# A change to a kernel

A Trainium2 kernel in raw Bass. Each change is traced through the code before it is run; then its result is given, and at the end why.

## The inputs

From the reference program:

~~~python
D_MODEL = 1024
BATCH = 1
SEQ = 256
DEPTH = 2
N_HEADS = 8
N_KV_HEADS = 2
HEAD_DIM = 64
ATTN_WIDTH = N_HEADS * HEAD_DIM
KV_WIDTH = N_KV_HEADS * HEAD_DIM
WINDOW = 128
BLOCK = 128
ROPE_DIM = HEAD_DIM // 4
ROPE_THETA = 500000.0
CONV_WIDTH = D_MODEL - ATTN_WIDTH
CONV_K = 3
MIX_WIDTH = ATTN_WIDTH + CONV_WIDTH
IN_WIDTH = ATTN_WIDTH + 2 * KV_WIDTH + 3 * CONV_WIDTH
SPLITS = (ATTN_WIDTH, ATTN_WIDTH + KV_WIDTH, ATTN_WIDTH + 2 * KV_WIDTH,
          ATTN_WIDTH + 2 * KV_WIDTH + CONV_WIDTH, ATTN_WIDTH + 2 * KV_WIDTH + 2 * CONV_WIDTH)
N_EXPERT_GROUPS = 4
EXPERTS_PER_GROUP = 8
N_EXPERTS = N_EXPERT_GROUPS * EXPERTS_PER_GROUP
TOP_K = 2
D_EXPERT = 512
MOE_BLOCK = 256
EPS = 1e-6
NEG_INF = -1e30
HEAD_DIM_2 = 128
ATTN_WIDTH_2 = N_HEADS * HEAD_DIM_2
IDX_HEADS = 16
IDX_DIM = 64
TOPK_MAX = 256
Q_BLOCK = 128
D_RNN = 1408
RNN_BLOCKS = 16
RNN_BLOCK_DIM = D_RNN // RNN_BLOCKS
CONV_WIDTH_2 = 4
LRU_C = 8.0
ROPE_THETA_2 = 10000.0
NORM_EPS = 1e-6
def setup_inputs(seed=0):
    out = dict(first_inputs(seed))
    for name, value in second_inputs(seed + 1).items():
        if name != "x":
            out[name + "_2"] = value
    return out
def setup_inputs(seed=0):
    import zlib
    import numpy as np
    out = dict(_drawn_inputs(seed))
    spreads = {}
    factors = {'attn_sink': 8.0,
     'norm_conv_out': 3.192,
     'b_router_group': 6.436,
     'b_router_expert': 4.127,
     'norm_g_2': 2.76,
     'conv_b_2': 3.291,
     'b_rg_2': 8.0,
     'b_ig_2': 8.0,
     'final_g_2': 2.78}
    for name, (base, spread) in spreads.items():
        noise = np.random.default_rng([zlib.crc32(name.encode()), seed]).standard_normal(out[name].shape)
        drawn = base * np.exp(spread * noise) if base else spread * noise
        out[name] = __import__('jax').numpy.asarray(drawn.astype(out[name].dtype))
    for name, factor in factors.items():
        out[name] = (out[name] * factor).astype(out[name].dtype)
    return out
~~~

## The kernel

This version passes the check below. Parts that the changes do not touch are left out, as marked.

~~~python
from contextlib import ExitStack
import numpy as np
import concourse.bass as bass
from concourse import mybir
F32 = mybir.dt.float32
F32R = mybir.dt.float32r
I32 = mybir.dt.int32
ALU = mybir.AluOpType
ACT = mybir.ActivationFunctionType
AX = mybir.AxisListType
P = 128
SEQ = 256
NT = SEQ // P
D = 1024
KD = D // P
# ... lines 16 to 24 left out
CW = D - QW
ROT1 = 8
GROUPS = 4
PER_GROUP = 8
NE = GROUPS * PER_GROUP
DE = 512
FE = DE // P
SLOTS = 64
ROUNDS = SEQ // SLOTS
ROUTER_W = GROUPS + NE
HD2 = 128
IH = 16
ID = 64
TOPK = min(256, SEQ // 4)
RNN = 1408
RT = RNN // P
# ... lines 41 to 49 left out
MB2 = MA2 + D
# ... lines 51 to 120 left out
class Steps:
# ... lines 122 to 134 left out
    def settle(self):
        if self.last is not None:
            self.eng.wait_ge(*self.last)
def program(nc, x_in, cols_in, rows_in, rope1_in, gains_in, router_in, w_in, w_out, w_gate, w_up, w_down,
            positions, w_in2, w_lru, w_oa, w_or, w_o, out):
    with ExitStack() as ctx:
        def sem(name):
            return ctx.enter_context(nc.semaphore(name))
        ring = ctx.enter_context(nc.sbuf_tensor("ring", [P, RING2, SLOT_F], F32))
        x = ctx.enter_context(nc.sbuf_tensor("x", [P, NT, D], F32))
        h = ctx.enter_context(nc.sbuf_tensor("h", [P, NT, D], F32))
# ... lines 146 to 150 left out
        zeros = ctx.enter_context(nc.sbuf_tensor("zeros", [P, P], F32))
        before = ctx.enter_context(nc.sbuf_tensor("before", [P, P], F32))
        iota_i = ctx.enter_context(nc.sbuf_tensor("iota_i", [P, SLOTS], I32))
        iota_f = ctx.enter_context(nc.sbuf_tensor("iota_f", [P, SLOTS], F32))
        cols = ctx.enter_context(nc.sbuf_tensor("cols", [P, DEPTH, NCOLS], F32))
        rows = ctx.enter_context(nc.sbuf_tensor("rows", [P, DEPTH * (ROUTER_W + HEADS) + INV2], F32))
        gain = ctx.enter_context(nc.sbuf_tensor("gain", [P, D], F32))
# ... lines 158 to 171 left out
        with nc.sbuf_tensor("work", [P, WORK], F32) as work:
            pass
        top = {}
        def carve(phase, *shape):
            n = int(np.prod(shape))
            at = top.get(phase, 0)
            top[phase] = at + n
            assert top[phase] <= WORK, (phase, top[phase])
            v = work[:, at:at + n]
            if len(shape) == 2:
                v = v.rearrange("p (a b) -> p a b", a=shape[0])
            if len(shape) == 3:
                v = v.rearrange("p (a b c) -> p a b c", a=shape[0], b=shape[1])
            return v
        window = carve("keep1", NT, SEQ)
        cos1 = carve("keep1", NROPE1)
        sin1 = carve("keep1", NROPE1)
        w_router = carve("keep1", KD, ROUTER_W)
        router_gain = carve("keep1", KD)
        top["mix1"] = top["moe"] = top["keep1"]
        qkv = carve("mix1", NT, QW + 2 * KVW)
        kswap = carve("mix1", NT, KVW)
        rt1 = carve("mix1", 4, NROPE1)
        qT1 = carve("mix1", HEADS // 2, SEQ)
        kT1 = carve("mix1", 2, SEQ)
        gb = carve("mix1", 4, SEQ)
        gc = carve("mix1", 4, SEQ)
        cu = carve("mix1", 4, SEQ + 2)
        yc = carve("mix1", 4, SEQ)
        yc_t = carve("mix1", SEQ)
        yT = carve("mix1", KD, SEQ)
        sq = carve("mix1", KD, SEQ)
        s1 = carve("mix1", 2, NT, SEQ)
        pT1 = carve("mix1", 2, NT, SEQ)
        xg = carve("moe", KD, 2 * SLOTS)
        pick = carve("moe", 2, NT, 2 * SLOTS)
        pair_gates = carve("moe", 2, NT, 2)
        hid = carve("moe", DE)
        hidT = carve("moe", FE * P)
# ... lines 211 to 216 stand in the diff
        y_hi, y_lo = y[:, 0], y[:, 1]
        extra = work[:, WORK - EXTRA * SLOT_F:].rearrange("p (a b) -> p a b", a=EXTRA)
        assert top["moe"] <= WORK - EXTRA * SLOT_F
        gain_second = work[:, 0:D]
        assert top["keep1"] >= D
        def gathered(half):
            return xg[:, half * KD // 2:(half + 1) * KD // 2].rearrange("p a b -> p (a b)")
        xr = carve("b2", RT, SEQ + TAPS2 - 1)
        top["b2"] += -top["b2"] % 8
        at_xc = top["b2"]
        xc = carve("b2", RT, SEQ)
        ra = carve("b2", RT, SEQ)
        at_ui = top["b2"]
        ui = carve("b2", RT, SEQ)
        qT = carve("b2", HEADS, SEQ)
        at_kT = top["b2"]
        kT = carve("b2", HEADS, SEQ)
        roped_at = top["b2"]
        roped = carve("b2", 4, 512)
        bias2 = carve("b2", 3 * P)
        iw = carve("b2", NT, IH)
        top["idx"] = roped_at
        relu = carve("idx", 2, 512)
        wk = carve("idx", 2, 3 * P)
        top["att"] = 0
        s2 = carve("att", 2, 3 * P)
        pT2 = carve("att", 2, 3 * P)
        assert top["att"] <= RT * (SEQ + 3)
# ... lines 245 to 252 left out
        def over_work(*parts):
            got, over = [], 0
            with ExitStack() as once:
                for name, at, *shape in parts:
                    if at > over:
                        once.enter_context(nc.sbuf_tensor(f"below_{name}", [P, at - over], F32))
                    got.append(once.enter_context(nc.sbuf_tensor(name, [P, *shape], F32R)))
                    over = at + int(np.prod(shape))
            return got
# ... lines 262 to 268 stand in the diff
        stream = ctx.enter_context(nc.sbuf_tensor("stream", [P, KD, 2, SEQ], F32R))
        hT_hi, hT_lo = stream[:, :, 0], stream[:, :, 1]
        w_hi = ctx.enter_context(nc.sbuf_tensor("w_hi", [P, CHUNKS, 512], F32R))
        w_lo = ctx.enter_context(nc.sbuf_tensor("w_lo", [P, CHUNKS, 512], F32R))
        banks = [ctx.enter_context(nc.psum_tensor(f"bank{b}", [P, 512], F32)) for b in range(BANKS)]
        psum_full = [sem(f"psum_full_{b}") for b in range(BANKS)]
        psum_read = [sem(f"psum_read_{b}") for b in range(BANKS)]
        x_loaded = [sem(f"x_loaded_{t}") for t in range(NT)]
        rope1_loaded = sem("rope1_loaded")
# ... lines 278 to 298 left out
        assign_ready = sem("assign_ready")
        trips_ready = sem("trips_ready")
        q_first_half = sem("q_first_half")
        angles_ready = sem("angles_ready")
        tables2_ready = sem("tables2_ready")
        lam_in = sem("lam_in")
        lam_exp = sem("lam_exp")
        decay_ready = sem("decay_ready")
        out_stored = sem("out_stored")
# ... lines 308 to 314 stand in the diff
        hT_lo_ready = sem("hT_lo_ready")
        chunk_hi = sem("chunk_hi")
        chunk_lo = sem("chunk_lo")
        chunk_used = sem("chunk_used")
        conv2_done = sem("conv2_done")
        tanh_ready = sem("tanh_ready")
        tanh_used = sem("tanh_used")
        root_ready = sem("root_ready")
        hidden_ready = sem("hidden_ready")
# ... lines 324 to 361 left out
        B2_PIECES = ([("in", Q2, 512), ("in", Q2 + 512, 512), ("in", K2, 512), ("in", K2 + 512, 512)]
# ... lines 363 to 368 left out
                     + [(kind, c0 + c, 256) for c in range(0, D, 256) for kind, c0 in (("in", MB2), ("or", 0))]
                     + [(kind, c0 + c, 256) for c in range(0, D, 256) for kind, c0 in (("in", MA2), ("oa", 0))]
# ... lines 371 to 409 left out
        MARKED0 = [sum(chunks_of(z) - (SPLIT[z][1] is not None) for z in range(q)) for q in range(len(SPLIT) + 1)]
        def chunk(layer, q, c):
            return layer * CHUNK0[-1] + CHUNK0[q] + c
        def chunk_left(eng, g):
# ... lines 414 to 416 left out
            if tile is not None and c == chunks_of(q) - 1:
# ... lines 418 to 436 left out
        def _(sp):
            for t in range(NT):
                sp.dma_start(x[:, t], x_in[t * P:(t + 1) * P]).then_inc(x_loaded[t], 16)
            for dst, src in ((rows[:], rows_in), (cols[:], cols_in), (pos_i[:], positions)):
                sp.dma_start(dst, src).then_inc(consts_loaded, 16)
            def left_by_experts(layer, slot):
                m = piece_last(TURN - MOE_RING + slot)
                sp.wait_ge(moe[layer][f"full{4 + m % 4}"], last_turn * PER_BANK + (m // 4 + 1))
# ... lines 445 to 457 left out
            def expert_piece(layer, e0, n):
                p, idx, slot = n // PER_PAIR, n % PER_PAIR, n % MOE_RING
                e = e0 + (2 * p + (idx % 2 if idx >= 4 else idx // 2))
                if idx >= 4:
                    src = w_down[layer].rearrange("e (p k) n -> e p k n", p=P)
                    dst = piece(slot, FE, D)
                else:
                    src = (w_gate if idx % 2 == 0 else w_up)[layer].rearrange("e (p k) n -> e p k n", p=P)
                    dst = piece(slot, KD, DE)
                sp.dma_start(dst, src[e]).then_inc(w_loaded[f"moe{layer}"][slot], 16)
            def experts(layer):
                for n in range(TURN):
# ... lines 470 to 474 left out
                    else:
                        m = piece_last(n - MOE_RING)
                        sp.wait_ge(moe[layer][f"full{4 + m % 4}"], m // 4 + 1)
                    expert_piece(layer, 0, n)
                sp.wait_ge(trips_ready, layer + 1)
                last = sp.value_load(trips_i[0:1, 1:2], min_val=GROUPS - 1, max_val=GROUPS * ROUNDS - 1)
                with sp.Fori(0, last) as i:
                    g = ((i + 1) % GROUPS) * PER_GROUP
                    for n in range(TURN):
                        m = piece_last((n - MOE_RING) % TURN)
                        sp.wait_ge(moe[layer][f"full{4 + m % 4}"],
# ... lines 486 to 492 left out
            for layer in range(DEPTH):
                for j, (kind, c0, n) in enumerate(B2_PIECES):
# ... lines 495 to 501 left out
                    if kind == "lru":
                        dst, src = ring[:, slot, 0:n], w_lru[layer, c0]
                    elif kind == "or":
                        dst = piece(slot, RT, n)
                        src = w_or[layer].rearrange("(k p) n -> p k n", p=P)[:, :, c0:c0 + n]
                    else:
                        w = {"in": w_in2, "oa": w_oa, "o": w_o}[kind]
                        dst = piece(slot, KD, n)
                        src = w[layer].rearrange("(k p) n -> p k n", p=P)[:, :, c0:c0 + n]
                    sp.dma_start(dst, src).then_inc(w_loaded["b2"][slot], 16)
# ... lines 512 to 516 left out
        def _(pool):
# ... lines 518 to 533 left out
            S(pool.iota(iota_i[:], [[1, SLOTS]], base=0, channel_multiplier=0))
# ... lines 535 to 541 left out
            def inverse_root(src, dst, n):
                pool.tensor_tensor(dst, src, power[:, 0:n], ALU.pow).then_inc(rstd_ready, 1)
# ... lines 544 to 547 left out
            for layer in range(DEPTH):
                inverse_rms(2 * layer)
                pool.wait_ge(router_loaded, 32 * (layer + 1))
                pool.tensor_tensor(w_router, w_router, router_gain.unsqueeze(2).to_broadcast([P, KD, ROUTER_W]), ALU.mult
# ... lines 552 to 574 left out
            for layer in range(DEPTH):
                inverse_rms(SECOND + layer)
                for q in range(QPAIR):
                    w = arrive2(pool, layer, SPLIT[q][0])
                    for k in range(KD):
# ... lines 580 to 582 left out
                        pool.tensor_tensor(w_lo[:, g % CHUNKS, 0:n], w[:, k], w_hi[:, g % CHUNKS, 0:n], ALU.subtract
# ... lines 584 to 586 left out
        def _(act):
# ... lines 588 to 594 left out
            def copy_hT(stage, *tiles):
                for j in tiles:
                    full(act, ("hT", stage, j))
                    act.copy(hT_part(j), bank(("hT", stage, j))[:].rearrange("p (a b) -> p a b", b=P)
                             ).then_inc(psum_read[TILE[("hT", stage, j)] % BANKS], 1)
            def empty(name, dst, src, func=ACT.Copy, **kw):
                full(act, name)
                act.activation(dst, src, func, **kw).then_inc(psum_read[TILE[name] % BANKS], 1)
# ... lines 603 to 612 left out
            for layer in range(DEPTH):
                if layer > 0:
                    for t in range(NT):
                        act.wait_ge(moe[layer - 1]["x_ready"], t + 1)
# ... lines 617 to 674 left out
                square(2 * layer + 1, 1)
                copy_hT(2 * layer + 1, 2)
                act.wait_ge(route_exp_in, 2 * layer + 1)
                act.activation(small[:, 3, :, 0:GROUPS], small[:, 2, :, 0:GROUPS], ACT.Exp).then_inc(route_exp_out, 1)
                act.wait_ge(route_exp_in, 2 * layer + 2)
                act.activation(stat[:, 40:42], stat[:, 38:40], ACT.Exp).then_inc(route_exp_out, 1)
                load_gain(2 * layer + 2)
                if layer == DEPTH - 1:
# ... lines 683 to 689 stand in the diff
                        act.wait_ge(M[f"read{4 + m % 4}"], i * PER_BANK + (m // 4 + 1))
                    def m_bank(m):
                        return banks[4 + m % 4]
                    for p in range(4):
                        m0 = PAIR_TILES * p
# ... lines 695 to 700 stand in the diff
                            m_full(m)
                            act.activation(hid[up, :].rearrange("s (f p) -> s f p", f=FE),
                                           m_bank(m)[gate, :].rearrange("s (p f) -> s f p", f=FE), ACT.Silu
                                           ).then_inc(M["silu"], 1)
                        m = m0 + T_HID
                        m_full(m)
                        act.copy(hidT, m_bank(m)[:]).then_inc(M[f"read{4 + m % 4}"], 1)
                        m_emptied(m0 + T_COMB)
                        for hf in range(2):
                            m = m0 + T_OUT + hf
# ... lines 711 to 721 stand in the diff
            for layer in range(DEPTH):
                stage = SECOND + layer
                for t in range(NT):
                    if layer == 0:
                        act.wait_ge(h_ready, NT * BETWEEN + t + 1)
                    else:
                        emptied(act, ("out2", layer - 1, 2 + t))
                    square(stage, t)
                    copy_hT(stage, *((0, 1) if t == 0 else (2,)))
# ... lines 731 to 733 left out
                act.copy(hT_hi, hT[:]).then_inc(hT_hi_ready, 1)
                def round_weights(q, k0, k1):
                    w = arrive2(act, layer, SPLIT[q][0])
                    for k in range(k0, k1):
# ... lines 738 to 740 left out
                        act.copy(w_hi[:, g % CHUNKS, 0:w.shape[2]], w[:, k]).then_inc(chunk_hi, 1)
                def empty_ropeT(c):
                    name = ("ropeT", layer, c)
                    if c < 12:
                        dst = (qT, kT, iqT)[c // 4]
                        pc, t = (c % 4) // 2, c % 2
                        empty(name, dst[:, 4 * pc:4 * pc + 4, t * P:(t + 1) * P],
# ... lines 748 to 764 left out
                for q in (QXR, QXR + 1, QXR + 2):
                    round_weights(q + 1, 0, CHUNKS)
                    for j in range(4 * (q - QXR), min(4 * (q - QXR) + 4, RT)):
                        full(act, ("xr", layer, j))
                        act.copy(xr[:, j, TAPS2 - 1:], bank(("xr", layer, j))[:, 0:SEQ]).then_inc(xr_half, 1)
# ... lines 770 to 820 left out
                def round_words(q, c0=0, c1=None):
                    words = arrived_words(act, layer, SPLIT[q][0])
                    for c in range(c0, chunks_of(q) if c1 is None else c1):
# ... lines 824 to 826 left out
                        act.copy(w_hi[:, g % CHUNKS, 0:src.shape[1]], src).then_inc(chunk_hi, 1)
                def round_merged(k):
                    act.wait_ge(merged_ready, KD * layer + k + 1)
                    act.copy(act_hi[:, k], merged[:, k]).then_inc(merged_hi, 1)
                round_words(QPAIR)
                emptied(act, ("gr", layer, 5))
                act.copy(act_hi[:], ui[:, 0:KD]).then_inc(ui_hi_ready, 1)
                act.copy(ui_hi_rest[:], ui[:, KD:]).then_inc(ui_hi_ready, 1)
                round_words(QPAIR + 1)
                emptied(act, ("ga", layer, HEADS - 1))
                for half in range(2):
                    g = ga_all[:, 4 * half:4 * half + 4]
                    S(act.activation(g, g, ACT.Silu), silu_ga)
                for pair in range(PAIRS):
# ... lines 841 to 848 left out
                    if pair == 0:
                        for half in range(2):
                            act.wait_ge(attn_gated, 2 * layer + half + 1)
                            act.copy(gated[:, 0, 4 * half:4 * half + 4], qT[:, 4 * half:4 * half + 4]).then_inc(gated_hi, 1)
# ... lines 853 to 864 left out
        def _(dve):
            S = Steps(dve, own_dve)
            def mean_square(stage, t):
                dve.wait_ge(sumsq_ready, NT * stage + t + 1)
                dve.tensor_scalar(stat[:, 2 + t:3 + t], stat[:, t:t + 1], 1.0 / D, EPS, ALU.mult, ALU.add
# ... lines 870 to 872 left out
            def scale_rows(stage, t, dst=h, k0=0, k1=KD):
# ... lines 874 to 878 left out
                into, of, by = dst[:, t], x[:, t], gain_second if stage == SECOND else gain[:]
# ... lines 880 to 884 left out
            def normalise(stage, t, dst=h):
                mean_square(stage, t)
                root_known(stage, t)
                scale_rows(stage, t, dst)
# ... lines 889 to 897 left out
            def second_block_tables():
# ... lines 899 to 910 left out
                S(dve.tensor_scalar(cos2[:], cos2[:], ROUNDER, None, ALU.subtract))
                for part in TWO_PI_PARTS:
                    S.settle()
                    S(dve.scalar_tensor_tensor(out=ang[:], in0=cos2[:], scalar=-part, in1=ang[:],
# ... lines 915 to 943 left out
            def first_mixer(layer):
# ... lines 945 to 963 left out
                for t in range(NT):
                    a, b = heads[t][:, :, 0:ROT1], heads[t][:, :, ROT1:2 * ROT1]
                    S(dve.tensor_tensor(a, tmp[0][t], tmp[1][t], ALU.subtract))
# ... lines 967 to 1018 left out
                for i in range(8):
                    hf, t, part = OUT1[i]
# ... lines 1021 to 1024 left out
                    S.marks(dve.scalar_tensor_tensor(out=xs, in0=bank(name)[:], scalar=stat[:, 12 + 2 * part + t:13 + 2 * part + t],
# ... lines 1026 to 1030 left out
            def pick_first(dst, src, mx, idx, wide, far):
                n = src.shape[-1]
                S(dve.tensor_tensor(dst, src, mx.unsqueeze(2).to_broadcast([P, NT, n]), ALU.is_equal))
                S.settle()
                S(dve.scalar_tensor_tensor(out=wide, in0=dst, scalar=-far, in1=idx, op0=ALU.mult, op1=ALU.add))
# ... lines 1036 to 1038 left out
                S(dve.tensor_tensor(dst, wide, stat[:, 42:44].unsqueeze(2).to_broadcast([P, NT, n]), ALU.is_equal))
                S.settle()
            def router(layer):
# ... lines 1042 to 1050 left out
                for t in range(NT):
                    rstd = stat[:, 4 + t:5 + t]
                    S(dve.scalar_tensor_tensor(out=small[:, 0, t, 0:GROUPS], in0=lg[:, t, 0:GROUPS], scalar=rstd,
                                               in1=bias[:, 0:GROUPS], op0=ALU.mult, op1=ALU.add))
                for t in range(NT):
                    rstd = stat[:, 4 + t:5 + t]
                    ins = dve.scalar_tensor_tensor(out=small[:, 1, t], in0=lg[:, t, GROUPS:ROUTER_W], scalar=rstd,
                                                   in1=bias[:, GROUPS:], op0=ALU.mult, op1=ALU.add)
# ... lines 1059 to 1062 left out
                gl = small[:, 0, :, 0:GROUPS]
# ... lines 1064 to 1066 left out
                S(dve.tensor_tensor(small[:, 2, :, 0:GROUPS], gl, gmax.unsqueeze(2).to_broadcast([P, NT, GROUPS]),
                                    ALU.subtract), route_exp_in)
                oh = small[:, 4, :, 0:GROUPS]
                idx_g = idx[:, 0:GROUPS].unsqueeze(1).to_broadcast([P, NT, GROUPS])
                pick_first(oh, gl, gmax, idx_g, small[:, 5, :, 0:GROUPS], 64.0)
                S(dve.tensor_scalar(oh, oh, -NEG, NEG, ALU.mult, ALU.add))
                S.settle()
                for t in range(NT):
                    S(dve.tensor_tensor(small[:, 6, t].rearrange("p (g e) -> p g e", g=GROUPS),
                                        small[:, 1, t].rearrange("p (g e) -> p g e", g=GROUPS),
                                        small[:, 4, t, 0:GROUPS].unsqueeze(2).to_broadcast([P, GROUPS, PER_GROUP]), ALU.add))
                S.settle()
                idx_e = idx.unsqueeze(1).to_broadcast([P, NT, NE])
# ... lines 1080 to 1090 left out
                S(dve.tensor_tensor(stat[:, 38:40], m2, m1, ALU.subtract), route_exp_in)
# ... lines 1092 to 1100 left out
            def gates(layer):
                dve.wait_ge(route_exp_out, 2 * layer + 2)
                S(dve.tensor_reduce(stat[:, 44:46], small[:, 3, :, 0:GROUPS], AX.X, ALU.add))
# ... lines 1104 to 1117 left out
            def turns(layer):
                S.settle()
                for r in range(1, ROUNDS):
                    S(dve.tensor_scalar(stat[:, 50 + r:51 + r], stat[:, 50:51], float(SLOTS * r), float(GROUPS),
                                        ALU.is_gt, ALU.mult))
                S.settle()
                S(dve.tensor_reduce(stat[:, 54:55], stat[:, 51:50 + ROUNDS], AX.X, ALU.add))
                S.settle()
                S(dve.tensor_scalar(trips_i[:, 1:2], stat[:, 54:55], float(GROUPS - 1), None, ALU.add))
                S(dve.tensor_scalar(trips_i[:, 0:1], stat[:, 54:55], float(GROUPS), None, ALU.add), trips_ready)
# ... lines 1128 to 1135 stand in the diff
                                            slots[:, t].unsqueeze(2).to_broadcast([P, 2, SLOTS]), ALU.is_equal),
                          M["picked"] if t == NT - 1 else None)
                    T.settle()
# ... lines 1139 to 1151 stand in the diff
                        dve.wait_ge(M[f"full{4 + m % 4}"], i * PER_BANK + (m // 4 + 1))
                    def m_bank(m):
                        return banks[4 + m % 4]
                    for p in range(4):
                        m0 = PAIR_TILES * p
# ... lines 1157 to 1162 stand in the diff
                            dve.wait_ge(M["silu"], i * 8 + (2 * p + side + 1))
                            act_h = hid[up, :].rearrange("s (f p) -> s f p", f=FE)
                            dve.tensor_tensor(act_h, act_h, m_bank(m)[up, :].rearrange("s (p f) -> s f p", f=FE), ALU.mult
                                              ).then_inc(M[f"read{4 + m % 4}"], 1)
                        e_next = cur + 2 * (p + 1) if p < 3 else nxt
                        picks(T, (p + 1) % 2, e_next)
                        gates_of_pair(T, (p + 1) % 2, e_next)
                        m = m0 + T_COMB
                        m_full(m)
                        dve.tensor_copy(comb[:, p % 2], m_bank(m)[:, 0:SEQ])
                        dve.tensor_copy(slot_gate[0:64], m_bank(m)[0:64, SEQ:SEQ + 1])
                        T.marks(dve.tensor_copy(slot_gate[64:P], m_bank(m)[64:P, SEQ + 1:SEQ + 2]),
                                M[f"read{4 + m % 4}"], i * PER_BANK + (m // 4 + 1))
                        for hf in range(2):
                            m = m0 + T_OUT + hf
                            cs = slice(hf * 512, (hf + 1) * 512)
                            dve.wait_ge(M["y_hi"], i * 8 + (2 * p + hf + 1))
                            T.settle()
# ... lines 1181 to 1190 stand in the diff
                        xs = x[:, t, hf * 512:(hf + 1) * 512]
                        S(dve.tensor_tensor(xs, banks[2 * t + hf][:], xs, ALU.add), M["x_ready"] if hf else None)
                for t in range(NT):
                    normalise(2 * layer + 2, t, h if layer + 1 < DEPTH else x)
            def second(layer):
                stage = SECOND + layer
                if layer == 0:
                    dve.wait_ge(tables2_ready, 1)
                    S.settle()
# ... lines 1200 to 1202 left out
                dve.tensor_tensor(hT_lo, hT[:], hT_hi, ALU.subtract).then_inc(hT_lo_ready, 1)
                for c in range(14):
# ... lines 1205 to 1209 left out
                    half = HD2 // 2 if c < 8 else ID // 2
                    t0 = 0 if c < 8 else HD2 // 2
                    nh = 512 // (2 * half) if c < 12 else 1
                    src = bank(name)[:, 0:nh * 2 * half].rearrange("p (h s d) -> p h s d", h=nh, s=2)
                    dst = roped[:, c % 4, 0:nh * 2 * half].rearrange("p (h s d) -> p h s d", h=nh, s=2)
                    tmp = ropetmp[:, c % 2, 0:nh * 2 * half].rearrange("p (h s d) -> p h s d", h=nh, s=2)
                    cs = cos2[:, t, t0:t0 + half].unsqueeze(1).to_broadcast([P, nh, half])
                    sn = sin2[:, t, t0:t0 + half].unsqueeze(1).to_broadcast([P, nh, half])
                    for s in range(2):
                        S(dve.tensor_tensor(dst[:, :, s], src[:, :, s], cs, ALU.mult))
# ... lines 1220 to 1223 left out
                    S.marks(dve.tensor_tensor(dst[:, :, 0], dst[:, :, 0], tmp[:, :, 0], ALU.subtract),
                            psum_read[TILE[name] % BANKS], uses(name))
                    S(dve.tensor_tensor(dst[:, :, 1], dst[:, :, 1], tmp[:, :, 1], ALU.add), roped2 if c < 12 else None)
# ... lines 1227 to 1276 left out
                S(dve.tensor_scalar(wk[:, 1], wk[:, 0], TAKEN, -NEG, ALU.is_equal, ALU.mult))
# ... lines 1278 to 1333 left out
                def rest_of_words(q, c0=0, c1=None):
                    words = arrived_words(dve, layer, SPLIT[q][0])
                    for c in range(c0, chunks_of(q) if c1 is None else c1):
# ... lines 1337 to 1340 left out
                        dve.tensor_tensor(w_lo[:, g % CHUNKS, 0:n], src, w_hi[:, g % CHUNKS, 0:n], ALU.subtract
                                          ).then_inc(chunk_lo, 1)
                def rest_of_merged(k):
                    dve.wait_ge(merged_hi, KD * layer + k + 1)
                    dve.tensor_tensor(merged_lo_t[:, k], merged[:, k], act_hi[:, k], ALU.subtract).then_inc(merged_lo, 1)
# ... lines 1346 to 1354 left out
                for part, (ks, hi) in enumerate(((slice(0, KD), act_hi[:]), (slice(KD, RT), ui_hi_rest[:]))):
                    dve.wait_ge(ui_hi_ready, 2 * layer + part + 1)
                    dve.tensor_tensor(ui_lo[:, ks], ui[:, ks], hi, ALU.subtract).then_inc(ui_lo_ready, 1)
                rest_of_words(QPAIR + 1)
                S.settle()
                for half in range(2):
                    dve.wait_ge(silu_ga, 2 * layer + half + 1)
                    y = qT[:, 4 * half:4 * half + 4]
                    S(dve.tensor_tensor(y, y, ga_all[:, 4 * half:4 * half + 4], ALU.mult), attn_gated)
                sig = [s2.rearrange("p a b -> p (a b)")[:, b * SEQ:(b + 1) * SEQ] for b in range(2)]
                for pair in range(PAIRS):
# ... lines 1366 to 1379 left out
                    if pair == 0:
                        for half in range(2):
                            hs = slice(4 * half, 4 * half + 4)
                            dve.wait_ge(gated_hi, 2 * layer + half + 1)
                            dve.tensor_tensor(gated[:, 1, hs], qT[:, hs], gated[:, 0, hs], ALU.subtract).then_inc(gated_lo, 1)
# ... lines 1385 to 1401 left out
            S(dve.tensor_scalar(slot_number, iota_f[:], 1.0, None, ALU.add))
# ... lines 1403 to 1416 left out
        def _(pe):
# ... lines 1418 to 1440 left out
                    emptied(pe, ("hT", stage, j))
            def by_token(name, w, n, t):
                claim(name)
                for k in range(KD):
                    mm = pe.matmul(bank(name)[:, 0:n], hT[:, k, t * P:(t + 1) * P], w[:, k, 0:n],
                                   start=(k == 0), stop=(k == KD - 1))
                done(mm, name)
            def by_feature(dst, w, f, rhs=None, nk=KD):
                rhs = hT if rhs is None else rhs
# ... lines 1450 to 1461 stand in the diff
                seg = f"mix{layer}"
                def arrive(j):
                    pe.wait_ge(w_loaded[seg][mixer_piece(j)], mixer_count(j))
                    return piece(mixer_piece(j), KD, MIX_PIECES[j][2])
                if layer > 0:
                    for t in range(NT):
                        turn_h(2 * layer, t, IDLE_EXPERTS if t == 0 else 0)
                        pe.wait_ge(q_first_half, 32)
# ... lines 1470 to 1510 left out
                def scores(hh):
# ... lines 1512 to 1514 left out
                    kk = kT1[r, 0 if hh % 2 == hh // 4 else 1]
                    for qb in range(NT):
                        mm = pe.matmul(bank(name)[:, qb * SEQ:(qb + 1) * SEQ], qT1[r, hh // 2, qb * P:(qb + 1) * P], kk,
                                       start=True, stop=True)
                    done(mm, name)
                def mixer_out(i):
                    hf, t, part = OUT1[i]
# ... lines 1522 to 1524 left out
                    for j in range(4):
                        mm = pe.matmul(bank(name)[:], yT[:, 4 * part + j, t * P:(t + 1) * P], w_[:, 4 * part + j],
# ... lines 1527 to 1562 left out
                for part in range(2):
                    for t in range(NT):
                        o = (2 * part + t) * P
                        for j in range(4):
                            mm = pe.matmul(bank(name)[:, o:o + P], sq[:, 4 * part + j, t * P:(t + 1) * P], ones[:],
# ... lines 1568 to 1607 left out
                M = moe[layer]
                seg = f"moe{layer}"
# ... lines 1610 to 1619 left out
                def turn(i, first):
                    def m_claim(m):
                        if m >= MOE_BANKS or not first:
                            pe.wait_ge(M[f"read{4 + m % 4}"], i * PER_BANK + m // 4)
                    def m_emptied(m):
                        pe.wait_ge(M[f"read{4 + m % 4}"], i * PER_BANK + (m // 4 + 1))
                    def m_bank(m):
                        return banks[4 + m % 4]
                    def m_done(mm, m):
                        mm.then_inc(M[f"full{4 + m % 4}"], 1)
                    def weights_in(p, idx):
                        n = PER_PAIR * p + idx
                        pe.wait_ge(w_loaded[seg][n % MOE_RING], (i * ROUND_TRIPS + (n // MOE_RING + 1)) * 16)
                        return piece(n % MOE_RING, *((KD, DE) if idx < 4 else (FE, D)))
                    def scatter(p):
# ... lines 1635 to 1637 left out
                        for t in range(NT):
                            for hf in range(2):
                                for part in (y_hi, y_lo):
                                    mm = pe.matmul(banks[2 * t + hf][:], comb[:, p % 2, t * P:(t + 1) * P],
                                                   part[:, hf * 512:(hf + 1) * 512],
                                                   start=(first and p == 0 and part is y_hi), stop=True,
                                                   skip_group_check=True)
                        return mm
                    for p in range(4):
# ... lines 1647 to 1656 stand in the diff
                            wg, wu = weights_in(p, 2 * side), weights_in(p, 2 * side + 1)
                            m_claim(m)
                            for k in range(KD):
                                if side == 0 and k % (KD // 2) == 0:
                                    m_emptied(m0 + T_XG + k // (KD // 2))
                                lhs = xg[:, k, side * SLOTS:(side + 1) * SLOTS]
                                pe.matmul(m_bank(m)[gate, :], lhs, wg[:, k], start=(k == 0), stop=(k == KD - 1),
                                          skip_group_check=True)
                                mu = pe.matmul(m_bank(m)[up, :], lhs, wu[:, k], start=(k == 0), stop=(k == KD - 1),
                                               skip_group_check=True)
                            m_done(mu, m)
                        if p > 0 or not first:
# ... lines 1669 to 1673 left out
                        for f in range(FE):
                            mm = pe.transpose(m_bank(m)[:, f * P:(f + 1) * P], hid[:, f * P:(f + 1) * P], ident[:])
                        m_done(mm, m)
                        m = m0 + T_COMB
                        m_claim(m)
                        pe.wait_ge(M["gated"], i * 4 + (p + 1))
                        for t in range(NT):
                            pe.transpose(m_bank(m)[:, t * P:(t + 1) * P], pick[:, b, t], ident[:])
                        for t in range(NT):
                            mm = pe.matmul(m_bank(m)[:, SEQ:SEQ + 2], pick[:, b, t], pair_gates[:, b, t],
                                           start=(t == 0), stop=(t == NT - 1))
                        m_done(mm, m)
# ... lines 1686 to 1689 left out
                        for hf in range(2):
                            for f in range(FE):
                                for side in range(2):
                                    r = slice(64 * side, 64 * side + 64)
                                    mm = pe.matmul(m_bank(m0 + T_OUT + hf)[r, :],
# ... lines 1695 to 1697 left out
                                    if f == FE - 1 and side == 1:
                                        m_done(mm, m0 + T_OUT + hf)
                turn(0, True)
                pe.wait_ge(trips_ready, layer + 1)
                more = pe.value_load(trips_i[0:1, 1:2], min_val=GROUPS - 1, max_val=GROUPS * ROUNDS - 1)
                with pe.Fori(0, more) as j:
                    turn(j + 1, False)
                for b in range(MOE_BANKS, BANKS):
                    pe.wait_ge(M[f"read{b}"], (more + 1) * PER_BANK)
                for t in range(NT):
                    for hf in range(2):
                        for part in (y_hi, y_lo):
                            mm = pe.matmul(banks[2 * t + hf][:], comb[:, 1, t * P:(t + 1) * P],
                                           part[:, hf * 512:(hf + 1) * 512], start=False, stop=True,
                                           skip_group_check=True)
                mm.then_inc(M["scattered"], 1)
            for layer in range(DEPTH):
# ... lines 1715 to 1747 left out
                def split_pair(pair, hi, lo, val_ready):
# ... lines 1749 to 1752 left out
                    for part in range(2):
                        q = QPAIR + 2 * pair + part
                        x_hi, x_lo = (hT_hi, hT_lo) if part == 0 else (hi, lo)
                        if part == 1:
                            pe.wait_ge(*val_ready)
                        nk = SPLIT[q][2] // 256
                        for c in range(chunks_of(q)):
                            g = chunk(layer, q, c)
                            pe.wait_ge(chunk_lo, g + 1)
                            for k in range(2 * c, min(2 * c + 2, nk)):
                                for f in range(2):
                                    dst = bank(names[f])[:, part * SEQ:(part + 1) * SEQ]
# ... lines 1765 to 1767 left out
                                    pe.matmul(dst, w_hi[:, g % CHUNKS, fs], hi_k, start=(k == 0), **kw)
                                    pe.matmul(dst, w_hi[:, g % CHUNKS, fs], lo_k, start=False, **kw)
                                    mm = pe.matmul(dst, w_lo[:, g % CHUNKS, fs], hi_k, start=False, **kw)
                                    if part == 1 and k == nk - 1:
                                        done(mm, names[f])
                            if part == 0 or c < chunks_of(q) - 1:
                                mm.then_inc(chunk_used, 1)
                def split_product(q, ready=None, x_hi=hT_hi, x_lo=hT_lo):
# ... lines 1776 to 1779 left out
                    for k in range(KD):
                        g = chunk(layer, q, k)
                        pe.wait_ge(chunk_lo, g + 1)
                        if ready is not None:
                            pe.wait_ge(ready, KD * layer + k + 1)
                        for t in range(NT):
                            dst, ts = bank(names[t])[:], slice(t * P, (t + 1) * P)
                            pe.matmul(dst, x_hi[:, k, ts], w_hi[:, g % CHUNKS], start=(k == 0), stop=False)
                            pe.matmul(dst, x_lo[:, k, ts], w_hi[:, g % CHUNKS], start=False, stop=False)
                            mm = pe.matmul(dst, x_hi[:, k, ts], w_lo[:, g % CHUNKS], start=False, stop=(k == KD - 1))
# ... lines 1790 to 1888 left out
def _columns(v):
    return v.reshape(-1, P).T
def _block_diagonal(w):
    whole = np.zeros((RNN, RNN), w.dtype)
    for b in range(RB):
        whole[b * RBD:(b + 1) * RBD, b * RBD:(b + 1) * RBD] = w[b]
    return np.concatenate([whole[i * P:(i + 1) * P, j * P:(j + 1) * P] for j, i in BLOCK_PAIRS], axis=1)
def kernel(**inputs):
# ... lines 1897 to 1916 left out
    gains = np.broadcast_to(gains[:, None], (gains.shape[0], P, D))
    router = np.concatenate([a["w_router_group"], a["w_router_expert"]], axis=2)
    lru = np.stack([np.stack([_block_diagonal(a[n][l]) for n in ("w_rg_2", "w_ig_2")]) for l in range(DEPTH)])
    arrays = {
        "x_in": a["x"].reshape(SEQ, D), "cols_in": cols, "rows_in": rows, "rope1_in": rope1, "gains_in": gains,
        "router_in": router, "w_in": a["w_in"], "w_out": a["w_out"], "w_gate": a["w_expert_gate"],
        "w_up": a["w_expert_up"], "w_down": a["w_expert_down"], "positions": a["positions_2"].reshape(NT, P).T,
# ... lines 1924 to 1929 left out
    out = nc.dram_tensor("out_dram", (SEQ, D), F32, kind="ExternalOutput").ap()
    program(nc, *args.values(), out)
    r = run_bass_kernel_spmd(nc, [{f"{k}_dram": v for k, v in arrays.items()}], core_ids=[0])
    return r.results[0]["out_dram"].reshape(1, SEQ, D)
~~~

## The check

Each version is built for the chip and then run in the instruction-level simulator with its race detector on. The run must end, and the outputs must be finite and agree with the reference within bounds. A version can fail by a data race, a semaphore race, a deadlock, NaN or inf, wrong values, a read of memory that it has not written, or a refusal by the build. The simulator fills memory that was never written with NaN and refuses most reads of bytes that still belong to an earlier tile.

## Change 1, to the kernel above

~~~diff
--- before.py
+++ after.py
@@ -211,6 +211,10 @@
         top["moe"] += -top["moe"] % 8
         at_comb = top["moe"]
         carve("moe", 2, SEQ)
+        at_parts = top["moe"]
+        carve("moe", 2, NT, D)
+        at_pick_r = top["moe"]
+        carve("moe", 2, NT, 2 * SLOTS)
         slot_gate = stat[:, 56:57]
         slot_number = small[:, 13].rearrange("p a b -> p (a b)")
         y = act_hi[:].rearrange("p a b -> p (a b)").rearrange("p (a b) -> p a b", a=2)
@@ -262,7 +266,9 @@
         ui_hi_rest, merged_lo_t, ui_lo, gated = over_work(("ui_hi_rest", 6 * SEQ, RT - KD, SEQ),
                                                           ("merged_lo_t", at_xc, KD, SEQ), ("ui_lo", at_ui, RT, SEQ),
                                                           ("gated", at_kT, 2, HEADS, SEQ))
-        comb, = over_work(("comb", at_comb, 2, SEQ))
+        comb, h_parts, pick_r = over_work(("comb", at_comb, 2, SEQ), ("h_parts", at_parts, 2, NT, D),
+                                          ("pick_r", at_pick_r, 2, NT, 2 * SLOTS))
+        h_hi, h_lo = h_parts[:, 0], h_parts[:, 1]
         ctx.enter_context(nc.sbuf_tensor("under_work", [P, WORK], F32))
         with nc.sbuf_tensor("ring_tail", [P, RING - RING2, SLOT_F], F32) as ring_tail:
             pass
@@ -308,7 +314,7 @@
         SEGS = ["mix0", "moe0", "mix1", "moe1", "b2"]
         w_loaded = {s: [sem(f"w_loaded_{s}_{k}") for k in range(RING + EXTRA)] for s in SEGS}
         moe = [{n: sem(f"moe{l}_{n}") for n in ["picked", "gated", "full4", "full5", "full6", "full7", "read4", "read5", "read6",
-                                                "read7", "silu", "y_hi", "scattered", "dve", "x_ready"]}
+                                                "read7", "silu", "y_hi", "scattered", "dve", "x_ready", "h_hi", "h_lo"]}
                for l in range(DEPTH)]
         roped2 = sem("roped2")
         hT_hi_ready = sem("hT_hi_ready")
@@ -683,7 +689,7 @@
                     full(act, ("rank", layer, 0))
                     act.dma_start(gain_second, gains_in[SECOND]).then_inc(gain_second_loaded, 16)
                 M = moe[layer]
-                def turn(i):
+                def turn(i, first):
                     def m_full(m):
                         act.wait_ge(M[f"full{4 + m % 4}"], i * PER_BANK + (m // 4 + 1))
                     def m_emptied(m):
@@ -695,6 +701,9 @@
                         m = m0 + T_XG
                         m_full(m)
                         act.copy(gathered(0), m_bank(m)[:]).then_inc(M[f"read{4 + m % 4}"], 1)
+                        if first and p == 0:
+                            for t in range(NT):
+                                act.copy(h_hi[:, t], h[:, t]).then_inc(M["h_hi"], 1)
                         for side in range(2):
                             m = m0 + T_GU + side
                             up, gate = (slice(0, 64), slice(64, P)) if side == 0 else (slice(64, P), slice(0, 64))
@@ -711,11 +720,11 @@
                             m_full(m)
                             act.activation(y_hi[:, hf * 512:(hf + 1) * 512], m_bank(m)[:], ACT.Copy, scale=slot_gate
                                            ).then_inc(M["y_hi"], 1)
-                turn(0)
+                turn(0, True)
                 act.wait_ge(trips_ready, layer + 1)
                 more = act.value_load(trips_i[0:1, 1:2], min_val=GROUPS - 1, max_val=GROUPS * ROUNDS - 1)
                 with act.Fori(0, more) as j:
-                    turn(j + 1)
+                    turn(j + 1, False)
             for t in range(NT):
                 act.wait_ge(moe[DEPTH - 1]["x_ready"], t + 1)
                 square(BETWEEN, t)
@@ -1128,8 +1137,13 @@
                 S.settle()
             def experts(layer):
                 M = moe[layer]
-                def picks(T, b, e0):
+                def picks(T, b, e0, whole=False):
                     slots = small[:, 14, :, bass.ds(e0, 2)]
+                    if not whole:
+                        for t in range(NT):
+                            dve.tensor_tensor(pick_r[:, b, t].rearrange("p (a b) -> p a b", a=2),
+                                              slot_number.unsqueeze(1).to_broadcast([P, 2, SLOTS]),
+                                              slots[:, t].unsqueeze(2).to_broadcast([P, 2, SLOTS]), ALU.is_equal)
                     for t in range(NT):
                         T(dve.tensor_tensor(pick[:, b, t].rearrange("p (a b) -> p a b", a=2),
                                             slot_number.unsqueeze(1).to_broadcast([P, 2, SLOTS]),
@@ -1139,13 +1153,13 @@
                     T(dve.tensor_scalar(slots, slots, -float(SLOTS), None, ALU.add))
                 def gates_of_pair(T, b, e0):
                     T(dve.tensor_copy(pair_gates[:, b], small[:, 12, :, bass.ds(e0, 2)]), M["gated"])
-                picks(S, 0, 0)
+                picks(S, 0, 0, whole=True)
                 gates(layer)
                 S.settle()
                 gates_of_pair(S, 0, 0)
                 turns(layer)
                 STEPS = 2 * 4
-                def turn(i, cur, nxt):
+                def turn(i, cur, nxt, first):
                     T = Steps(dve, M["dve"], {M["dve"].name: i * STEPS, M["picked"].name: i * 4 + 1,
                                               M["gated"].name: i * 4 + 1})
                     def m_full(m):
@@ -1157,6 +1171,10 @@
                         m = m0 + T_XG + 1
                         m_full(m)
                         dve.tensor_copy(gathered(1), m_bank(m)[:]).then_inc(M[f"read{4 + m % 4}"], 1)
+                        if first and p == 0:
+                            for t in range(NT):
+                                dve.wait_ge(M["h_hi"], t + 1)
+                                dve.tensor_tensor(h_lo[:, t], h[:, t], h_hi[:, t], ALU.subtract).then_inc(M["h_lo"], 1)
                         for side in range(2):
                             m = m0 + T_GU + side
                             up = slice(0, 64) if side == 0 else slice(64, P)
@@ -1181,10 +1199,10 @@
                             dve.scalar_tensor_tensor(out=y_lo[:, cs], in0=m_bank(m)[:], scalar=slot_gate, in1=y_hi[:, cs],
                                                      op0=ALU.mult, op1=ALU.subtract).then_inc(M[f"read{4 + m % 4}"], 1)
                     assert T.n[M["dve"].name] == STEPS
-                turn(0, 0, PER_GROUP)
+                turn(0, 0, PER_GROUP, True)
                 more = dve.value_load(trips_i[0:1, 1:2], min_val=GROUPS - 1, max_val=GROUPS * ROUNDS - 1)
                 with dve.Fori(0, more) as j:
-                    turn(j + 1, ((j + 1) % GROUPS) * PER_GROUP, ((j + 2) % GROUPS) * PER_GROUP)
+                    turn(j + 1, ((j + 1) % GROUPS) * PER_GROUP, ((j + 2) % GROUPS) * PER_GROUP, False)
                 dve.wait_ge(M["scattered"], 1)
                 for t in range(NT):
                     for hf in range(2):
@@ -1450,12 +1468,13 @@
                 for k in range(nk):
                     mm = pe.matmul(dst, w[:, k, f * P:(f + 1) * P], rhs[:, k], start=(k == 0), stop=(k == nk - 1))
                 return mm
-            def gather(dst, half, b):
+            def gather(dst, half, b, parts, wanted):
                 for kk in range(KD // 2):
                     k = half * KD // 2 + kk
                     for t in range(NT):
-                        mm = pe.matmul(dst[:, kk * P:(kk + 1) * P], h[:, t, k * P:(k + 1) * P], pick[:, b, t],
-                                       start=(t == 0), stop=(t == NT - 1))
+                        for part in parts:
+                            mm = pe.matmul(dst[:, kk * P:(kk + 1) * P], part[:, t, k * P:(k + 1) * P], wanted[:, b, t],
+                                           start=(t == 0 and part is parts[0]), stop=(t == NT - 1 and part is parts[-1]))
                 return mm
             pe.wait_ge(masks_ready, 1)
             for layer in range(DEPTH):
@@ -1647,10 +1666,13 @@
                         b = p % 2
                         m0 = PAIR_TILES * p
                         pe.wait_ge(M["picked"], i * 4 + (p + 1))
+                        whole = first and p == 0
+                        if first and p == 1:
+                            pe.wait_ge(M["h_lo"], NT)
                         for half in range(2):
                             m = m0 + T_XG + half
                             m_claim(m)
-                            m_done(gather(m_bank(m), half, b), m)
+                            m_done(gather(m_bank(m), half, b, (h,) if whole else (h_hi, h_lo), pick if whole else pick_r), m)
                         for side in range(2):
                             m = m0 + T_GU + side
                             up, gate = (slice(0, 64), slice(64, P)) if side == 0 else (slice(64, P), slice(0, 64))
~~~

### Trace

1. Hunks in order.
   - Carve: reserves `[2, NT, D]` at `at_parts` and `[2, NT, 2*SLOTS]` at `at_pick_r`.
   - `over_work`: F32R views `h_parts` (`h_hi`, `h_lo`) and `pick_r`.
   - Semaphores: `h_hi` and `h_lo` per layer.
   - ACT: `turn(i, first)`; copies `h` to `h_hi` in the first pair of the first turn; calls changed.
   - DVE: `picks` also writes `pick_r` unless `whole`; `turn` gains `first` and writes `h_lo`; calls changed.
   - PE: `gather` takes `parts` and `wanted`; pair 0 of turn 0 uses `h` and `pick`, all others use `h_hi`, `h_lo` and `pick_r`.

2. Do the views land on the carved words? `comb` ends at `at_comb + 512`, which equals `at_parts`. `h_parts` is 2\*2\*1024 = 4096 words and ends at `at_pick_r`. `pick_r` is 2\*2\*128 = 512 words. `if at > over` inserts no filler because `at == over`, so the three follow each other. Start offsets are multiples of 8 words. The addresses match.

3. Does the moe phase still fit? After keep1 come xg 1024, pick 512, pair_gates 8, hid 512, hidT 512, comb 512, then the new 4608: 7688 words. Keep1 is 512 + 288 + 8 + 2\*NROPE1. The printed b2 carves need 2849 + 7 of rounding up + 3\*2816 + 2\*2048 + 2048 + 384 + 32 = 17864 words, so WORK must be at least that. EXTRA and SLOT_F stand in omitted lines. With a slot of KD\*DE = 4096 words and two extra slots, about 9672 words remain against roughly 8.8K. The exact total cannot be formed, but the estimate fits. Total SBUF does not grow, since the views overlay `work`.

4. Who uses the new words in mix1? Relative to keep1, `h_parts` covers about 3080 to 7176 and `pick_r` reaches 7688. Those words hold parts of `qT1`, `kT1`, `gb`, `gc`, `cu` and `yc`. Can a mixer reader still be active when ACT writes `h_hi`? ACT first passes `m_full(m)` for T_XG. PE gathered only after `picked`, which DVE raises after mixer and router, and the router input depends on the mixer output. Those consumers are finished. `pick_r` is written by DVE in turn 0 after `m_full` of T_XG + 1, equally late.

5. Does the mixer of layer 1 rely on anything left in that range? `cu` has `SEQ + 2` columns, so two pad columns per block need zeros. `h_lo` overwrites them in layer 0's moe phase. If the pads are cleared once at the start, in layer 1 they hold residues of `h`. If they are cleared in each mixer, nothing is lost. The lines that clear them are left out, in Pool's setup or in `first_mixer`. This stays an open risk, not an established fault. The other overlaid buffers are computed data, rewritten in each mixer.

6. `h_hi`: `act.copy(h_hi[:, t], h[:, t]).then_inc(M["h_hi"], 1)` gives 1, then 2. DVE waits `t + 1`: 1 for t = 0, 2 for t = 1. ACT is the only incrementer and a strict FIFO, so value 1 means tile 0. The first half of the source `h` was already read by PE in the gather that ACT waited on, and PE waited for `picked` before that gather. DVE's subtraction then raises `h_lo` to 1 and 2, and PE waits `NT` = 2 before pair 1. That wait also covers `h_hi`, because DVE waited on it. The semaphores are per layer, so layer 1 starts from zero.

7. Could this close a cycle? Pair 0, turn 0: PE gathers from `h` and raises both XG banks. ACT empties the first, DVE the second. ACT writes two tiles without waiting for DVE. DVE waits only for those, writes `h_lo`, and goes on to silu. PE reaches its `h_lo` wait at pair 1, and DVE's producer sits before all its later waits of pair 0. No edge runs back from PE pair 1. In Fori turns `first` is False on ACT, DVE and PE, so there are no leftover waits.

8. Is `pick_r` complete when PE reads it? DVE issues its two writes before the two `pick` writes, and `picked` is on the last `pick`. The Trainium skill (TensorE page) calls DVE's queue strict FIFO, and the increment is attached to a later DVE write, so the earlier ones precede it. Trips: p = 0 writes buffer 1 for pair 1; p = 1 writes buffer 0 for pair 2; p = 2 writes 1 for pair 3; p = 3 writes 0 for the next turn's pair 0. The initial call with `whole=True` writes only `pick[0]`, and PE uses `pick` exactly there. Every later read has a writer.

9. Can DVE overwrite `pick_r` early? In pair p it writes buffer (p+1)%2, last read by the gather of pair p-1. DVE has passed T_XG + 1 full of pair p, and matmuls complete in program order. Closed. The `slots` decrement follows `T.settle()` on the later `pick` writes, so `pick_r` saw the undecremented values. Its reads sit beside `pick`'s and use the same values.

10. Accumulation flags: the order is t0 hi, t0 lo, t1 hi, t1 lo; start only on the first, stop only on the last. The PSUM page of the Trainium skill says a start clears bits in the whole bank, not data. Each kk group is finished before the next starts, so finished columns survive.

11. Operands: both sides are F32R on the split path and F32 on the whole path. `h_hi` and `h_lo` are written through F32R outputs, `pick_r` holds 0 and 1, and the output is 128 columns. Each product is exact and hi + lo restores `h` closely, so values barely move.

12. Does `h` change while still needed? DVE rewrites it in `normalise` only after `scattered`, and DVE itself waited for ACT's copies. In layer 1, ACT overwrites `h_hi` only after PE, in order, has finished layer 0's last gather.

13. Semaphores rise by 4; by estimate the printed families still fit.

14. Weighing: handshakes, rotation, flags and types close. The riskiest new access is PE's gather from `h_hi`/`h_lo` in pair 1, closed by `pe.wait_ge(M["h_lo"], NT)`. What remains is the overlay on `cu`'s pads, and the unprinted space constants. The forecast is a pass.

Verdict before the run: it passes the check (chance of passing: 71 in 100).

### Result

The version passed the check. It also gave the right result on a Trainium2 chip.

## Why change 1 passed

A near version read memory that it had not written, or went out of bounds:

~~~text
RuntimeError: Attempt to read data for sbuf tensor work (id: 33) accessed memory that's potentially conflicting with
  - pick_r (line 263, 
~~~

From that version to this one:

~~~diff
--- before.py
+++ after.py
@@ -205,6 +205,4 @@
         pT1 = carve("mix1", 2, NT, SEQ)
         xg = carve("moe", KD, 2 * SLOTS)
-        top["moe"] += -top["moe"] % 8
-        at_pick = top["moe"]
         pick = carve("moe", 2, NT, 2 * SLOTS)
         pair_gates = carve("moe", 2, NT, 2)
@@ -216,4 +214,6 @@
         at_parts = top["moe"]
         carve("moe", 2, NT, D)
+        at_pick_r = top["moe"]
+        carve("moe", 2, NT, 2 * SLOTS)
         slot_gate = stat[:, 56:57]
         slot_number = small[:, 13].rearrange("p a b -> p (a b)")
@@ -267,6 +267,6 @@
                                                           ("merged_lo_t", at_xc, KD, SEQ), ("ui_lo", at_ui, RT, SEQ),
                                                           ("gated", at_kT, 2, HEADS, SEQ))
-        pick_r, comb, h_parts = over_work(("pick_r", at_pick, 2, NT, 2 * SLOTS), ("comb", at_comb, 2, SEQ),
-                                          ("h_parts", at_parts, 2, NT, D))
+        comb, h_parts, pick_r = over_work(("comb", at_comb, 2, SEQ), ("h_parts", at_parts, 2, NT, D),
+                                          ("pick_r", at_pick_r, 2, NT, 2 * SLOTS))
         h_hi, h_lo = h_parts[:, 0], h_parts[:, 1]
         ctx.enter_context(nc.sbuf_tensor("under_work", [P, WORK], F32))
@@ -1138,8 +1138,13 @@
             def experts(layer):
                 M = moe[layer]
-                def picks(T, b, e0):
+                def picks(T, b, e0, whole=False):
                     slots = small[:, 14, :, bass.ds(e0, 2)]
+                    if not whole:
+                        for t in range(NT):
+                            dve.tensor_tensor(pick_r[:, b, t].rearrange("p (a b) -> p a b", a=2),
+                                              slot_number.unsqueeze(1).to_broadcast([P, 2, SLOTS]),
+                                              slots[:, t].unsqueeze(2).to_broadcast([P, 2, SLOTS]), ALU.is_equal)
                     for t in range(NT):
-                        T(dve.tensor_tensor(pick_r[:, b, t].rearrange("p (a b) -> p a b", a=2),
+                        T(dve.tensor_tensor(pick[:, b, t].rearrange("p (a b) -> p a b", a=2),
                                             slot_number.unsqueeze(1).to_broadcast([P, 2, SLOTS]),
                                             slots[:, t].unsqueeze(2).to_broadcast([P, 2, SLOTS]), ALU.is_equal),
@@ -1149,5 +1154,5 @@
                 def gates_of_pair(T, b, e0):
                     T(dve.tensor_copy(pair_gates[:, b], small[:, 12, :, bass.ds(e0, 2)]), M["gated"])
-                picks(S, 0, 0)
+                picks(S, 0, 0, whole=True)
                 gates(layer)
                 S.settle()
~~~

The easiest place to break is the second name for the 0/1 selection. `pick` is a slice of `work`, while `pick_r` is an F32R tensor laid over `work`, and PE needs both. Every gather but that of pair 0 in the first turn reads `pick_r`. That one gather reads `pick`, and in every pair so do `pe.transpose(m_bank(m)[:, t * P:(t + 1) * P], pick[:, b, t], ident[:])` and the matmul with `pair_gates`.

The near version placed `pick_r` at `at_pick`, on the bytes of `pick`, and `picks` wrote only `pick_r`. The message reports a read of `work` that conflicts with `pick_r`. Likely it is one of PE's reads of `pick`; the message names no instruction. The rule comes from the message and the stated check: most reads through one tensor of bytes last written under another are refused.

This version reserves separate words, `at_pick_r = top["moe"]`, and `picks` writes both tensors unless `whole`. The initial call writes `pick[:, 0]`, which is all that pair 0 of the first turn reads. Each later call writes both before `M["picked"]`. The halves follow the same rule: `h_hi` and `h_lo` are written under their own names, DVE waits on `M["h_hi"]` before it reads `h_hi`, and `pe.wait_ge(M["h_lo"], NT)` stands before PE's first read of either. Whether the near version would harm a chip is not run.

The trace in hindsight. The forecast was right. Steps 6 to 9 decided it: handshake, writers and buffer rotation. The decisive separation of names was only partly reached. Step 2 checked addresses, and step 8 listed writers, but neither asked what reading `work` under `pick` requires.

Step 8 is false in "PE uses `pick` exactly there": PE also reads `pick` in the transposes and the gate matmul of all four pairs of every turn. Those reads are safe because `picks` still writes `pick` on every call.

Step 3's fit rests on a guessed slot size and extra count, step 4's list of overlaid mixer buffers on `NROPE1`, which is not printed, step 5 on left-out lines for the `cu` pads, step 11's "Each product is exact" on no printed rule, step 13 on an estimate. The result settles that the build finds room and that values stay within bounds, the pads included.

To carry over. When a change adds a second, differently typed tensor over a work buffer, list every remaining read under the old name and check that those bytes are still written under that name before each read.
